# A change to a kernel

A Trainium2 kernel in raw Bass. Each change is traced through the code before it is run; then its result is given, and at the end why.

## The inputs

From the reference program:

~~~python
D_MODEL = 1024
BATCH = 1
SEQ = 256
DEPTH = 2
GRID_W = 64
CTX_LEN = 256
N_EVEN = (DEPTH + 1) // 2
N_ODD = DEPTH // 2
EPS = 1e-6
GLA_HEADS = 4
GLA_DK = D_MODEL // 16
GLA_DV = D_MODEL // 8
GLA_RANK = 16
GLA_TAU = 16.0
GLA_CHUNK = 64
ML_HEADS = 4
ML_D = D_MODEL // 8
ML_CONV = 3
ML_CHUNK = 64
D_INNER = 2 * D_MODEL
SSD_HEADDIM = 64
SSD_HEADS = D_INNER // SSD_HEADDIM
SSD_GROUPS = 4
SSD_HPG = SSD_HEADS // SSD_GROUPS
SSD_STATE = 128
SSD_CONV = 3
SSD_CHUNK = 128
D_FF = 2816
FFN_CONV = 3
GLA_QK = GLA_HEADS * GLA_DK
GLA_V = GLA_HEADS * GLA_DV
ML_W = ML_HEADS * ML_D
EVEN_SIZES = (GLA_QK, GLA_QK, GLA_V, GLA_V, ML_W, ML_W, ML_W, ML_W, 4 * ML_HEADS)
EVEN_IN = sum(EVEN_SIZES)
SSD_BC = SSD_GROUPS * SSD_STATE
SSD_CONV_CH = D_INNER + 2 * SSD_BC
ODD_SIZES = (D_INNER, SSD_CONV_CH, 2 * SSD_HEADS)
ODD_IN = sum(ODD_SIZES)
DEPTH_2 = 1
HEAD_DIM = 64
BRANCH_WIDTH = D_MODEL // 2
N_BRANCHES = 4
Q_BLOCK = 128
FOX_HEADS = BRANCH_WIDTH // HEAD_DIM
LRU_BLOCKS = 8
def setup_inputs(seed=0):
    out = dict(first_inputs(seed))
    for name, value in second_inputs(seed + 1).items():
        if name != "x":
            out[name + "_2"] = value
    return out
def setup_inputs(seed=0):
    import zlib
    import numpy as np
    out = dict(_drawn_inputs(seed))
    spreads = {}
    factors = {'norm_ffn_g': 2.996,
     'ffn_conv_b': 6.872,
     'gla_ab': 7.436,
     'ml_conv_b': 8.0,
     'gla_norm_g': 7.282,
     'ml_norm_g': 3.371,
     'ssd_conv_b': 6.172,
     'ssd_d': 6.419,
     'ssd_norm_g': 3.463,
     'b_forget_2': 21.368,
     'qn_a_2': 8.0,
     'kn_a_2': 8.0,
     'conv_b_2': 5.325,
     'b_rg_a_2': 180.331,
     'b_rg_x_2': 62.397,
     'qn_c_2': 8.0,
     'kn_c_2': 8.0,
     'cmp_pos_2': 29.034,
     'ln_v_g_2': 7.893,
     'b_spatial_2': 2.904}
    for name, (base, spread) in spreads.items():
        noise = np.random.default_rng([zlib.crc32(name.encode()), seed]).standard_normal(out[name].shape)
        drawn = base * np.exp(spread * noise) if base else spread * noise
        out[name] = jnp.asarray(drawn.astype(out[name].dtype))
    for name, factor in factors.items():
        out[name] = (out[name] * factor).astype(out[name].dtype)
    return out
~~~

## The kernel

This version passes the check below. Parts that the changes do not touch are left out, as marked.

~~~python
from contextlib import ExitStack, contextmanager
import numpy as np
import concourse.bass as bass
from concourse import mybir
F32 = mybir.dt.float32
F32R = mybir.dt.float32r
BF16 = mybir.dt.bfloat16
I32 = mybir.dt.int32
ALU = mybir.AluOpType
ACT = mybir.ActivationFunctionType
AX = mybir.AxisListType
P = 128
D = 1024
KD = D // P
CTX, LAT = 256, 256
T = CTX + LAT
TT = T // P
# ... lines 18 to 27 left out
MH, MD = 4, 128
# ... lines 29 to 35 left out
CB, CS = 32, 16
# ... lines 37 to 87 left out
class Count:
    def __init__(self, sem):
        self.sem, self.base, self.total = sem, 0, 0
    def up(self, n=1):
        self.total += n
        return self.sem, n
    def at(self, n):
        return self.sem, self.base + n
    def now(self):
        return self.sem, self.total
class Kit:
# ... lines 99 to 115 left out
        self.bank = ctx.enter_context(nc.psum_tensor("banks", [P, BANKS, 512], F32))
# ... lines 117 to 136 left out
    def stage_end(self):
        for s in self.pool:
            s.base = s.total
# ... lines 140 to 172 left out
def rsqrt(act, link, out, total, eps, scale):
    link(act.activation(out, total, ACT.Ln, bias=eps, scale=scale))
    return act.activation(out, out, ACT.Exp, scale=-0.5)
# ... lines 176 to 192 left out
def token_products(K, tile, width_h, tokens, width, cols=None):
# ... lines 194 to 202 left out
def run_products(K, rounds, low_on="dve", mods=None):
    with K.scope():
        _run_products(K, rounds, low_on, mods)
def _run_products(K, rounds, low_on, mods):
# ... lines 207 to 222 left out
    done0 = K.done.total
# ... lines 224 to 229 left out
    for i in range(n_blocks):
        K.low_done[low_on].total += 1
# ... lines 232 to 235 left out
    with nc.Block() as block:
# ... lines 237 to 269 left out
        def high_part(act, i):
# ... lines 271 to 273 left out
            act.activation(w_hi[:, (part0 + i) % PARTS, :], K.ring[:, PLACE[first + i] % RING, :],
                           ACT.Copy).then_inc(*K.high_done.up())
# ... lines 276 to 281 left out
        def _(act):
# ... lines 283 to 289 left out
            for e, it in enumerate(items):
# ... lines 291 to 310 left out
                act.activation(raw[:, i % RAW, 0:c.n], bank[:, 0:c.n], ACT.Copy).then_inc(*free_act.up())
# ... lines 312 to 357 left out
class Modulator:
    def __init__(self, K, cond):
        self.K, self.cond = K, cond
        self.unread = K.take(2, D, dtype=BF16)
        self.planned = K.mod_done.total
# ... lines 363 to 366 left out
    def block(self, dve, place, b):
        K = self.K
        layer, j = divmod(b - FIRST_TILE["mod0"] // TPB, 48)
        wait_loaded(K, dve, place)
        for c in range(2):
            if K.mod_done.total >= 2:
                dve.wait_ge(K.mod_done.sem, K.mod_done.total - 1)
# ... lines 374 to 376 left out
        K = self.K
# ... lines 378 to 413 left out
        def empty(dve, link, bank, n=n):
# ... lines 415 to 425 left out
def normalise(K, t0, gain, shift_scale=None, into_x=False):
    with K.scope():
        _normalise(K, t0, gain, shift_scale, into_x)
def _normalise(K, t0, gain, shift_scale, into_x):
# ... lines 430 to 433 left out
    with nc.Block() as block:
        @block.scalar
        def _(act):
# ... lines 437 to 445 left out
            def high_part(k):
                act.wait_ge(*(whole if shift_scale else normed).at(k + 1))
                act.activation(K.h_parts(n, k)[0], out[:, k, :], ACT.Copy).then_inc(*high.up())
# ... lines 449 to 491 left out
def split(K, pairs):
    (high,) = K.counts(1)
    with K.nc.Block() as block:
        @block.scalar
        def _(act):
            for whole, hi, lo in pairs:
                act.activation(hi, whole, ACT.Copy).then_inc(*high.up())
# ... lines 499 to 545 left out
def feed_forward(K, layer, t0, mods=None):
    n = T - t0
    normalise(K, t0, f"ffn_g{layer}", (layer, 24, 32))
    with K.scope():
# ... lines 550 to 552 left out
        for j in range(KF):
            for half in range(2):
                c = half * KF + j
# ... lines 556 to 561 left out
                conv = Conv(n, K.col(f"conv_w{layer}", 4 * 44 + c), K.col(f"conv_b{layer}", c),
                            conv_taps_ffn(lambda tap, c=c: K.col(f"conv_w{layer}", tap * 44 + c), t0 == 0),
                            finish if half else None, post if half else None)
                rounds.append([Item(tile_products(first + (2 * j + half) * KD, KD, lambda k: K.h_parts(n, k), n),
# ... lines 566 to 588 left out
def even_mixer(K, cond_top, a2):
# ... lines 590 to 597 left out
    split(K, [(f[name][:, j, :], *K.h_parts(T, base + j)) for name, base in (("gg", 0), ("mq", 4)) for j in range(4)])
    run_products(K, residual_items(K, "even_out", KD, lambda k: K.h_parts(T, k), 0,
                                   lambda m, which: K.mod[:, 0, 16 + m, which:which + 1]))
def even_features(K):
    f = {}
    f["gq"], f["gk"], f["gg"] = K.take(2, T), K.take(2, T), K.take(4, T)
    f["mq"], f["mk"] = K.take(4, T), K.take(4, T)
    f["gv"], f["mv"], f["mo"] = K.take(TT, GW), K.take(TT, MH, MD + 1), K.take(TT, GW)
    f["low"], f["li"], f["lf"] = K.take(T), K.take(T), K.take(T)
    return f, K.take(4, T)
def even_projection(K, f, a2, modulator):
# ... lines 609 to 612 left out
    def put(dest, func, scale=1.0):
        return lambda act, bank: act.activation(dest, bank[0:dest.shape[0], :], func, scale=scale)
    for name, n, func, scale in (("gq", 2, ACT.Copy, GK ** -0.5), ("gk", 2, ACT.Copy, 1.0), ("gg", 4, ACT.Silu, 1.0)):
# ... lines 616 to 618 left out
    for name, base in (("mq", 0), ("mk", 4)):
# ... lines 620 to 627 left out
    for name in ("gv", "mv", "mo"):
        groups = token_products(K, tile, T, range(TT), GW)
        def empty(i, name=name):
            if name == "mv":
                return lambda act, bank: act.activation(f["mv"][:, i, :, 0:MD],
                                                        bank.rearrange("p (h v) -> p h v", v=MD), ACT.Copy)
            return put(f[name][:, i, :], ACT.Sigmoid if name == "mo" else ACT.Copy)
        rounds.append([Item(g, empty(i)) for i, g in enumerate(groups)])
        tile += 4 * KD
    for dest, m, bias in ((f["low"], 48, None), (f["li"], 36, "ml_li_b"), (f["lf"], 36, "ml_lf_b")):
        def empty(act, bank, dest=dest, m=m, bias=bias):
            if bias is None:
                return act.activation(dest[0:m, :], bank[0:m, :], ACT.Copy)
# ... lines 641 to 645 left out
    with K.nc.Block() as block:
# ... lines 647 to 651 left out
        def _(pool):
            pool.memset(f["mv"][:, :, :, MD:MD + 1], 1.0)
    K.stage_end()
def gla_decays(K, f, a2, la, masks):
# ... lines 656 to 659 left out
    with nc.Block() as block:
        @block.gpsimd
        def _(pool):
            link = Link(pool, pool_step)
            for l in range(1, GLEVELS + 1):
                size, half = 1 << l, 1 << (l - 1)
                n = P // size
                for s_from in (half, 0):
                    m = masks[:, l - 1, :].rearrange("p (b w) -> p b w", w=size)[:, :, half - s_from:size - s_from]
                    link(pool.memset(m, 1.0))
                    link(pool.affine_select(out=m, in_=m, compare_op=ALU.is_ge, fill=0.0, base=-s_from,
                                            pattern=[[-size, n], [0, half]], channel_multiplier=1))
                    link(pool.affine_select(out=m, in_=m, compare_op=ALU.is_ge, fill=0.0, base=s_from + half - 1,
                                            pattern=[[size, n], [0, half]], channel_multiplier=-1))
# ... lines 674 to 690 left out
        def _(dve):
# ... lines 692 to 695 left out
            for d in range(2):
                for pair in range(2):
                    for c in range(TT):
# ... lines 699 to 704 left out
def gla(K, f, cum, masks):
# ... lines 706 to 709 left out
    att = K.take(2, TT, 2, P)
    state = K.take(dp, 3, P)
    cend = K.take(dp, TT)
    kend = factor[:, (GLEVELS + 1) % NF, :, :, :].rearrange("p i a t -> p (i a) t")
    kend_t = factor[:, GLEVELS % NF, :, :, :].rearrange("p i a (c t) -> p (i a) c t", c=TT)
    distances, exps, made, scored, taken, vector_step, pool_step, scalar_step = K.counts(8)
    with nc.Block() as block:
        @block.gpsimd
        def _(pool):
            for l in range(1, GLEVELS + 1):
                size, half = 1 << l, 1 << (l - 1)
                if l > NF:
                    pool.wait_ge(*scored.at(4 * (l - NF + 1)))
# ... lines 723 to 725 left out
                early, late = slice(0, half), slice(half, size)
                f_mid, b_mid = (v.broadcast_to([P, n, half]) for v in (fwd[:, :, half - 1:half], bwd[:, :, half:half + 1]))
# ... lines 728 to 731 left out
            pool.wait_ge(*scored.at(4 * (GLEVELS - NF + 2)))
            for d in range(2):
# ... lines 734 to 736 left out
                ins = pool.tensor_tensor(o, view[:, :, at:at + 1].broadcast_to([P, 2 * TT, P]), view, ALU.subtract)
            ins.then_inc(*distances.up())
        @block.vector
        def _(dve):
            n_bank = 0
            def take_scores(l):
                nonlocal n_bank
                for i in range(4):
                    n_bank += 1
                    dve.wait_ge(*scored.at(n_bank))
# ... lines 747 to 783 left out
        def _(pe):
            n = 0
            def scores(q, k):
                nonlocal n
                for i in range(4):
                    if n >= BANKS:
                        pe.wait_ge(*taken.at(n - BANKS + 1))
                    r = slice(GK * (i % 2), GK * (i % 2) + GK)
                    for j in range(4):
                        c, pair = 2 * (i // 2) + j // 2, j % 2
                        mm = pe.matmul(K.bank[:, n % BANKS, j * P:j * P + P], k[r, pair, c * P:c * P + P],
                                       q[r, pair, c * P:c * P + P], start=True, stop=True)
                    mm.then_inc(*scored.up())
                    n += 1
            scores(f["gq"], f["gk"])
            for l in range(1, GLEVELS + 1):
                pe.wait_ge(*made.at(l))
                scores(factor[:, l % NF, 0, :, :], factor[:, l % NF, 1, :, :])
# ... lines 802 to 805 left out
def gla_states(K, f, ke, kend_t, cend, state):
    nc = K.nc
    turned, kept, summed, updated = K.counts(4)
    with nc.Block() as block:
        @block.tensor
        def _(pe):
            for i in range(4):
                for c in range(TT):
                    mm = pe.transpose(K.bank[:, i, c * P:c * P + P], ke[:, i, c * P:c * P + P], K.ident[:])
                mm.then_inc(*turned.up())
            for step in range(3):
                for i in range(4):
                    c = CHUNK_ORDER[i // 2][step]
                    if step == 0:
                        pe.wait_ge(*kept.at(i + 1))
# ... lines 821 to 828 left out
        def _(act):
            for i in range(4):
                act.wait_ge(*turned.at(i + 1))
                act.activation(kend_t[:, i, :, :], K.bank[:, i, :].rearrange("p (c k) -> p c k", k=P),
                               ACT.Copy).then_inc(*kept.up())
# ... lines 834 to 846 left out
def gla_outputs(K, f, att, qc, state, spare, unread):
# ... lines 848 to 851 left out
    ss, rt = K.take(TT, GH), K.take(TT, GH)
    def bank(c, h):
        return K.bank[:, 4 * (h % 2) + c, (h // 2) * GV:(h // 2) * GV + GV]
    with nc.Block() as block:
        @block.tensor
        def _(pe):
            for c in range(TT):
# ... lines 859 to 870 left out
            for c in range(TT):
# ... lines 872 to 876 left out
        def _(act):
            for c in range(TT):
# ... lines 879 to 886 left out
        def _(dve):
# ... lines 888 to 890 left out
            for c in range(TT):
                for e in range(2):
                    ins = dve.tensor_tensor(on[:, c, :].rearrange("p (h v) -> p h v", v=GV)[:, e:GH:2, :],
                                            K.bank[:, 4 * e + c, 0:2 * GV].rearrange("p (h v) -> p h v", v=GV),
                                            last(rt[:, c, e:GH:2], GV), ALU.mult)
                ins.then_inc(*scaled.up())
            for c in range(TT):
                dve.wait_ge(*turned.at(c + 1))
                for h in range(GH):
                    dve.scalar_tensor_tensor(f["gg"][:, h, c * P:c * P + P], K.bank[:, c, h * P:h * P + P],
                                             K.col("gla_norm", h), f["gg"][:, h, c * P:c * P + P], ALU.mult, ALU.mult)
    K.stage_end()
def mlstm_key_tiles(d):
    if d == 0:
        return [(s, [(s, TT)]) for s in range(TT)]
    return [(0, [(0, 1), (2, 4)]), (1, [(0, 4)]), (2, [(2, 3)]), (3, [(2, 4)])]
def mlstm_gates(K, f, peak, parts, gcol, ecol):
    nc = K.nc
    R = 36
    li, lf = f["li"][0:R, :], f["lf"][0:R, :]
    e, run, em = (K.take(T)[0:R, :] for _ in range(3))
    step_a, step_v, logged, peaks, ems = K.counts(5)
    ones_r, spread_rows = K.take(T), K.take(T)
    with nc.Block() as block:
        @block.gpsimd
        def _(pool):
            pool.memset(ones_r, 1.0).then_inc(*peaks.up())
            pool.memset(run, 0.0).then_inc(*peaks.up())
            pool.memset(peak, 0.0).then_inc(*peaks.up())
            pool.memset(spread_rows, 0.0).then_inc(*peaks.up())
        @block.scalar
        def _(act):
            link = Link(act, step_a)
            link(act.activation(e, lf, ACT.Abs))
            link(act.activation(e, e, ACT.Exp, scale=-1.0))
            act.activation(e, e, ACT.Ln, bias=K.small[0:R, 1:2], scale=1.0).then_inc(*logged.up())
            act.wait_ge(*ems.at(1))
            act.activation(em, em, ACT.Exp, scale=-1.0)
        @block.vector
        def _(dve):
            link = Link(dve, step_v)
            dve.wait_ge(*logged.at(1))
            link(dve.scalar_tensor_tensor(e, lf, 0.0, e, ALU.min, ALU.subtract))
            dve.wait_ge(*peaks.at(4))
            def scans(out, data0, src, op0, op1):
                link(dve.tensor_tensor_scan(out[0:4, :], data0(0, slice(0, T)), src[0:4, :], 0.0, op0, op1))
                b = slice(32, 36)
                link(dve.tensor_tensor_scan(out[b, 0:CTX][:, ::-1], data0(32, slice(0, CTX))[:, ::-1],
                                            src[b, 0:CTX][:, ::-1], 0.0, op0, op1))
                link(dve.tensor_tensor_scan(out[b, CTX:T][:, ::-1], data0(32, slice(CTX, T))[:, ::-1],
                                            src[b, CTX:T][:, ::-1], out[b, 0:1], op0, op1))
            scans(run, lambda r, c: ones_r[r:r + 4, c], e, ALU.mult, ALU.add)
            link(dve.tensor_tensor(li, li, run, ALU.subtract))
            scans(peak, lambda r, c: li[r:r + 4, c], li, ALU.max, ALU.max)
            dve.tensor_tensor(em, run, peak, ALU.add).then_inc(*ems.up())
            link(dve.tensor_copy(parts, spread_rows))
            link(dve.tensor_copy(parts[0:R, :], peak))
            dve.tensor_tensor(parts[64:64 + R, :], peak, parts[0:R, :].bitcast(F32), ALU.subtract)
    K.stage_end()
    turned, = K.counts(1)
    with nc.Block() as block:
        @block.tensor
        def _(pe):
            for c in range(TT):
                pe.transpose(K.bank[:, 0, c * R:c * R + R], li[:, c * P:c * P + P], K.ident[0:R, 0:R])
                mm = pe.transpose(K.bank[:, 1, c * R:c * R + R], em[:, c * P:c * P + P], K.ident[0:R, 0:R])
            mm.then_inc(*turned.up())
        @block.scalar
        def _(act):
            act.wait_ge(*turned.at(1))
            act.activation(gcol.rearrange("p c r -> p (c r)"), K.bank[:, 0, 0:TT * R], ACT.Copy, scale=-1.0)
            act.activation(ecol.rearrange("p c r -> p (c r)"), K.bank[:, 1, 0:TT * R], ACT.Copy)
    K.stage_end()
def mlstm(K, f):
    nc = K.nc
    R = 36
    gcol, ecol = K.take(TT, R), K.take(TT, R)
    parts, pick = K.take(T, dtype=F32R), K.take(64, dtype=F32R)
    with K.scope():
        mlstm_gates(K, f, K.take(T)[0:R, :], parts, gcol, ecol)
    NW = 3
    W = K.take(NW, TT, T)
    qk = K.take(2, TT, T)
# ... lines 974 to 989 stand in the diff
                h, d = u // 2, u % 2
                if u >= 2:
                    pe.wait_ge(*eased.at(u - 1))
# ... lines 993 to 999 stand in the diff
            for u in range(UNITS):
# ... lines 1001 to 1025 stand in the diff
                    for a, b in ranges:
                        w = W[:, u % NW, s, a * P:b * P]
                        ins = dve.tensor_tensor(w, w, qk[:, h % 2, s, a * P:b * P], ALU.mult)
                link(ins)
                diagonal = W[:, u % NW, :, :].rearrange("p s (c t) -> p (s c) t", t=P)[:, 0:TT * TT:TT + 1, :]
                tri = K.tri_b if d else K.tri_f
                dve.tensor_tensor(diagonal, diagonal, mid(tri[:], TT), ALU.mult).then_inc(*weighted.up())
            def divide(u):
                h, d = u // 2, u % 2
# ... lines 1035 to 1048 stand in the diff
                    else:
                        ins = dve.scalar_tensor_tensor(acc, o, dn[:, t:t + 1], acc, ALU.mult, ALU.add)
                ins.then_inc(*unit_done.up())
                dve.wait_ge(*unit_done.now())
            dve.tensor_copy(pick[0:64, :], K.ident[0:64, 0:64])
            dve.tensor_copy(pick[64:P, :], K.ident[64:P, 64:P]).then_inc(*picks.up())
            for u in range(UNITS):
                weigh(u)
                if u:
                    divide(u - 1)
# ... lines 1059 to 1069 stand in the diff
                act.wait_ge(*raised.at(u + 1))
                if u >= NW:
                    act.wait_ge(*made.at(u - NW + 1))
                tiles = mlstm_key_tiles(d)
                for s, ranges in tiles:
                    for a, b in ranges:
                        ins = act.activation(W[:, u % NW, s, a * P:b * P], K.bank[:, PEAK[u % 2], a * P:b * P], ACT.Relu,
# ... lines 1077 to 1083 stand in the diff
                act.wait_ge(*eased.at(u + 1))
                tiles = mlstm_key_tiles(d)
                for s, ranges in tiles:
                    for a, b in ranges:
                        w = W[:, u % NW, s, a * P:b * P]
# ... lines 1089 to 1097 stand in the diff
    ss, rt = K.take(TT, MH), K.take(TT, MH)
    with nc.Block() as block:
        @block.vector
        def _(dve):
            link = Link(dve, vector_step)
            dve.tensor_tensor(hacc, hacc, f["mo"], ALU.mult).then_inc(*gatedh.up())
            dve.wait_ge(*rooted.at(1))
            link(dve.reciprocal(rt, rt))
            for c in range(TT):
                v = hacc[:, c, :].rearrange("p (h v) -> p h v", v=MD)
                dve.tensor_tensor(v, v, last(rt[:, c, :], MD), ALU.mult).then_inc(*scaled.up())
            for c in range(TT):
                dve.wait_ge(*turned.at(c + 1))
                for h in range(MH):
                    dve.tensor_scalar(f["mq"][:, h, c * P:c * P + P], K.bank[:, c, h * P:h * P + P],
                                      K.col("ml_norm", h), None, ALU.mult)
        @block.scalar
        def _(act):
            act.wait_ge(*gatedh.at(1))
            for c in range(TT):
                for h in range(MH):
                    ins = act.activation(squares[:, MH * c + h, :], hacc[:, c, h * MD:h * MD + MD], ACT.Square,
                                         accum_out=ss[:, c, h:h + 1])
            ins.then_inc(*squared.up())
            act.wait_ge(*squared.at(1))
            act.activation(rt, ss, ACT.Sqrt, bias=K.small[:, 0:1], scale=1.0 / MD).then_inc(*rooted.up())
        @block.tensor
        def _(pe):
            for c in range(TT):
                pe.wait_ge(*scaled.at(c + 1))
                for h in range(MH):
                    mm = pe.transpose(K.bank[:, c, h * P:h * P + P], hacc[:, c, h * MD:h * MD + MD], K.ident[:])
                mm.then_inc(*turned.up())
    K.stage_end()
def log1p_small(link, dve, e, t, w, w2):
    link(dve.tensor_scalar(t, e, 2.0, None, ALU.add))
    link(dve.reciprocal(t, t))
    link(dve.tensor_tensor(w, e, t, ALU.mult))
    link(dve.tensor_tensor(w2, w, w, ALU.mult))
    link(dve.tensor_scalar(t, w2, 1.0 / 17.0, None, ALU.mult))
    for n in (15, 13, 11, 9, 7, 5, 3):
        link(dve.scalar_tensor_tensor(t, t, 1.0 / n, w2, ALU.add, ALU.mult))
    link(dve.scalar_tensor_tensor(t, t, 1.0, w, ALU.add, ALU.mult))
    link(dve.tensor_scalar(e, t, 2.0, None, ALU.mult))
def odd_mixer(K):
    with K.scope():
        zs, xl, xc = K.take(KI, LAT), K.take(KI, LAT), K.take(KI, CTX)
        bt, ct, dt = K.take(SG, T), K.take(SG, LAT), K.take(T)[0:64, :]
        ssd_projection(K, zs, xl, xc, bt, ct, dt)
        cum, dcol = K.take(T)[0:64, :], K.take(8, 64)
        with K.scope():
            ssd_steps(K, dt, cum, dcol)
        xt, bs, state = K.take(TT, SI), K.take(LT, SG, SN), K.take(2, SI)
        ssd_turn(K, xc, xl, bt, xt, bs)
        wx = xc.rearrange("p a t -> p (a t)").rearrange("p (c x) -> p c x", c=2)
        ssd_context(K, wx, xt, bs, dcol, state)
        cb = xt[:, 0:2, :].rearrange("p c x -> p (c x)")[:, 0:2 * SG * 3 * P]
        spare = (bs.rearrange("p c g n -> p (c g n)"), xt[:, 0:2, :].rearrange("p c x -> p (c x)")[:, 2 * SG * 3 * P:])
        cb = cb.rearrange("p (d g b t) -> p d g b t", d=2, g=SG, b=3)
        with K.scope():
            ssd_latent(K, xl, xt[:, LT:TT, :], wx, bt, ct, cb, state, cum, dcol, spare)
        ssd_combine(K, xl, zs, xc)
        split(K, [(xl[:, c, :], *K.h_parts(LAT, c)) for c in range(KI)])
    run_products(K, residual_items(K, "ssd_out", KI, lambda k: K.h_parts(LAT, k), CTX,
                                   lambda m, which: K.mod[:, 1, 16 + m, which:which + 1]))
def ssd_projection(K, zs, xl, xc, bt, ct, dt):
    first = FIRST_TILE["ssd_in"]
    rounds, tile = [], first
    for c in range(24):
        n = T if c < 20 else LAT
        def finish(act, acc, c=c):
            if c < 16:
                act.activation(xc[:, c, :], acc[:, 0:CTX], ACT.Silu)
                return act.activation(xl[:, c, :], acc[:, CTX:T], ACT.Silu)
            return act.activation(bt[:, c - 16, :] if c < 20 else ct[:, c - 20, :], acc, ACT.Silu)
        conv = Conv(n, K.col("ssd_conv_w", 24 + c), K.col("ssd_conv_b", c),
                    conv_taps_1d(lambda tap, c=c: K.col("ssd_conv_w", tap * 24 + c), n // 256), finish)
        rounds.append([Item(tile_products(tile, KD, lambda k, n=n: K.h_parts(T, k, T - n, T), n), None, "act", conv)])
        tile += KD
    for c in range(KI):
# ... lines 1178 to 1231 left out
def ssd_turn(K, xc, xl, bt, xt, bs):
    nc = K.nc
    turned, kept = K.counts(2)
    jobs = []
    for c in range(TT):
# ... lines 1237 to 1241 left out
    with nc.Block() as block:
        @block.tensor
        def _(pe):
            for j, (src, _d) in enumerate(jobs):
                if j >= BANKS:
                    pe.wait_ge(*kept.at(j - BANKS + 1))
# ... lines 1248 to 1251 left out
        def _(act):
            for j, (_s, dest) in enumerate(jobs):
                act.wait_ge(*turned.at(j + 1))
                act.activation(dest, K.bank[:, j % BANKS, :], ACT.Copy).then_inc(*kept.up())
    K.stage_end()
def ssd_context(K, wx, xt, bs, dcol, state):
    nc = K.nc
    weighted, summed = K.counts(2)
    with nc.Block() as block:
# ... lines 1261 to 1279 left out
        def _(act):
            for i in range(2 * SG):
                act.wait_ge(*summed.at(i + 1))
                act.activation(state[:, i // SG, (i % SG) * 512:(i % SG) * 512 + 512], K.bank[:, i, :], ACT.Copy)
    K.stage_end()
def ssd_latent(K, xl, xf, xb, bt, ct, cb, state, cum, dcol, spare):
# ... lines 1286 to 1308 left out
    NW, NX, NY, AHEAD = 6, 5, 3, 2
# ... lines 1310 to 1450 left out
IN2 = [("qa", 4, "Copy"), ("ka", 4, "Copy"), ("qc", 4, "Copy"), ("kd", 4, "Copy"), ("xb", 4, "Copy"), ("kc", 1, "Copy"),
       ("vc", 1, "Copy"), ("ud", 4, "Gelu"), ("ga", 4, "Silu"), ("gb", 4, "Silu"), ("gc", 4, "Silu"), ("gd", 4, "Silu"),
# ... lines 1453 to 1478 left out
        self.K = K
        self.rg, self.spatial, self.spatial_b, self.ln = K.take(2, KB, P), K.take(8, P), K.take(P), K.take(BW)
    def load(self, sync):
        K = self.K
# ... lines 1483 to 1508 left out
def project2(K, f):
    first = FIRST_TILE["in2"]
    rounds, tile = [], first
    func_of = {"Copy": ACT.Copy, "Gelu": ACT.Gelu, "Silu": ACT.Silu, "Sigmoid": ACT.Sigmoid}
# ... lines 1513 to 1518 left out
    for name, n, func in IN2:
        if name == "ud":
            token_round("va", BW, ACT.Copy)
            tile += 4 * KD
            token_round("vs", 256, ACT.Copy)
# ... lines 1524 to 1537 left out
def qk_norms(K, f):
# ... lines 1539 to 1542 left out
    with nc.Block() as block:
# ... lines 1544 to 1553 left out
        def _(pe):
            for i in range(4):
                pe.wait_ge(*squared.at(i + 1))
                for half in range(2):
                    mm = pe.matmul(K.bank[:, 2 * i + half, :], K.head_ones[:],
                                   sq[:, i, 2 * half:2 * half + 2, :].rearrange("p a t -> p (a t)"), start=True, stop=True)
# ... lines 1560 to 1597 left out
def attention(K, q, k, v, addmask, row_bias, o, sums, gate, add):
# ... lines 1599 to 1605 left out
    scored, masked, negated, exped, turned, kept, used, finished, vector_step = K.counts(9)
    SCORE, TURN, OUT, N_SCORE, AHEAD = 0, 4, 6, 4, 3
    with nc.Block() as block:
        @block.tensor
        def _(pe):
            def score(u):
# ... lines 1612 to 1620 left out
                mm.then_inc(*scored.up())
            def turn(u):
                t, h = units[u]
                pe.wait_ge(*exped.at(u + 1))
                if u >= 2:
                    pe.wait_ge(*kept.at(u - 1))
# ... lines 1627 to 1629 left out
            def weigh(u):
                t, h = units[u]
                pe.wait_ge(*kept.at(u + 1))
                for c in range(t + 1):
                    mm = pe.matmul(K.bank[:, OUT + t, h * HD:h * HD + HD], pt[:, u % NP, c, :], v(c, h),
# ... lines 1635 to 1645 left out
        def _(dve):
            link = Link(dve, vector_step)
            for u, (t, h) in enumerate(units):
                n = (t + 1) * P
                w = s[:, u % NS, 0:n]
                dve.wait_ge(*scored.at(u + 1))
# ... lines 1652 to 1659 left out
            for t in range(LT):
# ... lines 1661 to 1665 left out
                link(dve.tensor_tensor(dest.rearrange("p (h v) -> p h v", v=HD),
                                       K.bank[:, OUT + t, :].rearrange("p (h v) -> p h v", v=HD),
# ... lines 1668 to 1671 left out
        def _(act):
            n = len(units)
            def keep(u):
                t, h = units[u]
                act.wait_ge(*turned.at(u + 1))
                if u >= NP:
                    act.wait_ge(*used.at(u - NP + 1))
                act.activation(pt[:, u % NP, 0:t + 1, :].rearrange("p c t -> p (c t)"),
                               K.bank[:, TURN + u % 2, 0:(t + 1) * P], ACT.Copy).then_inc(*kept.up())
            for u, (t, h) in enumerate(units):
# ... lines 1682 to 1685 left out
                if u:
                    keep(u - 1)
            keep(n - 1)
# ... lines 1689 to 1705 left out
def compressed_attention(K, f, o, sums, side):
# ... lines 1707 to 1719 left out
    with nc.Block() as block:
        @block.sync
        def _(sync):
            for i, name in enumerate(("kc", "vc")):
                for half in range(2):
                    sync.dma_start(swapped[HD * half:HD * half + HD, i, :],
                                   f[name][HD - HD * half:P - HD * half, 0, :]).then_inc(*loads.up(16))
# ... lines 1727 to 1736 left out
        def _(dve):
            link = Link(dve, vector_step)
            for own in (True, False):
                if not own:
                    dve.wait_ge(*loads.at(64))
                for i, name in enumerate(("kc", "vc")):
                    for odd in range(2):
# ... lines 1744 to 1746 left out
                        for a in range(2):
                            half = slice(a * CS // 2, a * CS // 2 + CS // 2)
                            dve.tensor_tensor(tb[r, i, half, g, :], src[:, :, odd, a:a + NC], last(pos[:, half, odd], NC),
# ... lines 1750 to 1793 left out
    scored, shifted, exped, ready, turned, kept, made, vector_step = K.counts(8)
    live = prob[:, :, :, 0:NC]
    with nc.Block() as block:
        @block.tensor
        def _(pe):
            for t in range(LT):
# ... lines 1800 to 1803 left out
                mm.then_inc(*scored.up())
# ... lines 1805 to 1810 left out
            for t in range(LT):
                pe.wait_ge(*kept.at(t + 1))
# ... lines 1813 to 1817 left out
        def _(dve):
            link = Link(dve, vector_step)
            for t in range(LT):
                dve.wait_ge(*scored.at(t + 1))
# ... lines 1822 to 1840 left out
        def _(act):
# ... lines 1842 to 1844 left out
            for t in range(LT):
                act.wait_ge(*turned.at(t + 1))
                act.activation(turned_p[:, t, :, :].rearrange("p g t -> p (g t)"), K.bank[:, 4 + t, 0:2 * P],
                               ACT.Copy).then_inc(*kept.up())
# ... lines 1849 to 1963 left out
def merge(K, f, out):
# ... lines 1965 to 1967 left out
    with K.scope():
        tmp, total = K.take(LAT), K.take(LAT)
# ... lines 1970 to 1972 left out
        for n in range(KD):
            for b in range(4):
                def empty(dve, link, bank, n=n, b=b):
                    if b == 0:
                        return dve.tensor_tensor(total, bank[:, 0:LAT], f["mg"][:, b * KD + n, :], ALU.mult)
                    link(dve.tensor_tensor(tmp, bank[:, 0:LAT], f["mg"][:, b * KD + n, :], ALU.mult))
                    ins = dve.tensor_tensor(total, total, tmp, ALU.add)
                    if b == 3:
                        link(ins)
                        link(dve.tensor_copy(merged_hi[:, n, :], total))
                        ins = dve.tensor_tensor(merged_lo[:, n, :], total, merged_hi[:, n, :].bitcast(F32), ALU.subtract)
# ... lines 1984 to 1997 left out
        K = Kit(nc, ctx, dram)
# ... lines 1999 to 2025 left out
def lay_out(v):
# ... lines 2027 to 2030 left out
        up = v["ffn_w_up"][l]
# ... lines 2032 to 2035 left out
    gq, gk, gv, gg, mq, mk, mv, mo, mg = np.split(w, np.cumsum([256, 256, 512, 512, 512, 512, 512, 512]), axis=1)
# ... lines 2037 to 2040 left out
    parts["even_in"] = [feature_tiles(x) for x in (gq, gk, gg, mq, mk)] + [token_tiles(x) for x in (gv, mv, mo)] + \
# ... lines 2042 to 2134 left out
~~~

## The check

Each version is built for the chip and then run in the instruction-level simulator with its race detector on. The run must end, and the outputs must be finite and agree with the reference within bounds. A version can fail by a data race, a semaphore race, a deadlock, NaN or inf, wrong values, a read of memory that it has not written, or a refusal by the build. The simulator fills memory that was never written with NaN and refuses most reads of bytes that still belong to an earlier tile.

## Change 1, to the kernel above

~~~diff
--- before.py
+++ after.py
@@ -974,16 +974,17 @@
     hacc = K.take(TT, GW)
     den = K.take(2, TT)
     raised, scored, kept, eased, exped, weighted, made, unit_done, picks, vector_step = K.counts(10)
-    PEAK, QK, OUT = (0, 7), 1, 5
+    PEAK, QK, OUT = (0, 7), 1, (3, 5)
     UNITS = 2 * MH
     with nc.Block() as block:
         @block.tensor
         def _(pe):
-            def scores(h):
-                if h:
-                    pe.wait_ge(*kept.at(h))
-                for s in range(TT):
-                    mm = pe.matmul(K.bank[:, QK + s, :], f["mk"][:, h, s * P:s * P + P], f["mq"][:, h, :],
+            def scores(h, half):
+                if h or half:
+                    pe.wait_ge(*kept.at(2 * h + half))
+                for i in range(2):
+                    s = 2 * half + i
+                    mm = pe.matmul(K.bank[:, QK + i, :], f["mk"][:, h, s * P:s * P + P], f["mq"][:, h, :],
                                    start=True, stop=True)
                 mm.then_inc(*scored.up())
             def spread(u):
@@ -993,7 +994,8 @@
                 r = h + 32 * d
                 pe.matmul(K.bank[:, PEAK[u % 2], :], pick[:, r:r + 1].broadcast_to([P, P]), parts,
                           start=True, stop=True).then_inc(*raised.up())
-            scores(0)
+            scores(0, 0)
+            scores(0, 1)
             pe.wait_ge(*picks.at(1))
             spread(0)
             spread(1)
@@ -1001,25 +1003,27 @@
                 h, d = u // 2, u % 2
                 if u + 2 < UNITS:
                     spread(u + 2)
+                if d == 1 and h + 1 < MH:
+                    scores(h + 1, 1)
                 pe.wait_ge(*weighted.at(u + 1))
-                if u:
-                    pe.wait_ge(*unit_done.at(u))
+                if u >= 2:
+                    pe.wait_ge(*unit_done.at(u - 1))
                 tiles = mlstm_key_tiles(d)
                 for t in range(TT):
                     seen = [s for s, ranges in tiles if any(a <= t < b for a, b in ranges)]
-                    o = K.bank[:, OUT + t // 2, (t % 2) * 256:(t % 2) * 256 + MD + 1]
+                    o = K.bank[:, OUT[u % 2] + t // 2, (t % 2) * 256:(t % 2) * 256 + MD + 1]
                     for j, s in enumerate(seen):
                         mm = pe.matmul(o, W[:, u % NW, s, t * P:t * P + P], f["mv"][:, s, h, :],
                                        start=(j == 0), stop=(j == len(seen) - 1))
                 mm.then_inc(*made.up())
                 if d == 0 and h + 1 < MH:
-                    scores(h + 1)
+                    scores(h + 1, 0)
         @block.vector
         def _(dve):
             link = Link(dve, vector_step)
             def weigh(u):
                 h, d = u // 2, u % 2
-                dve.wait_ge(*kept.at(h + 1))
+                dve.wait_ge(*kept.at(2 * h + 2))
                 dve.wait_ge(*exped.at(u + 1))
                 tiles = mlstm_key_tiles(d)
                 for s, ranges in tiles:
@@ -1035,14 +1039,14 @@
                 r = h + 32 * d
                 dve.wait_ge(*made.at(u + 1))
                 dn = den[:, u % 2, :]
-                total = K.bank[:, OUT:OUT + 2, :].rearrange("p b (u x) -> p b u x", x=256)[:, :, :, MD]
+                total = K.bank[:, OUT[u % 2]:OUT[u % 2] + 2, :].rearrange("p b (u x) -> p b u x", x=256)[:, :, :, MD]
                 floor = ecol[:, :, r].rearrange("p (b u) -> p b u", u=2)
                 dn2 = dn.rearrange("p (b u) -> p b u", u=2)
                 link(dve.scalar_tensor_tensor(dn2, total, -1.0, floor, ALU.mult, ALU.max))
                 link(dve.tensor_tensor(dn2, total, dn2, ALU.max))
                 link(dve.reciprocal(dn, dn))
                 for t in range(TT):
-                    o = K.bank[:, OUT + t // 2, (t % 2) * 256:(t % 2) * 256 + MD]
+                    o = K.bank[:, OUT[u % 2] + t // 2, (t % 2) * 256:(t % 2) * 256 + MD]
                     acc = hacc[:, t, h * MD:h * MD + MD]
                     if d == 0:
                         ins = dve.tensor_scalar(acc, o, dn[:, t:t + 1], None, ALU.mult)
@@ -1059,11 +1063,12 @@
             divide(UNITS - 1)
         @block.scalar
         def _(act):
-            def keep(h):
-                act.wait_ge(*scored.at(h + 1))
+            def keep(h, half):
+                act.wait_ge(*scored.at(2 * h + half + 1))
                 if h >= 2:
                     act.wait_ge(*weighted.at(2 * h - 2))
-                act.activation(qk[:, h % 2, :, :], K.bank[:, QK:QK + TT, :], ACT.Copy, scale=MD ** -0.5).then_inc(*kept.up())
+                act.activation(qk[:, h % 2, 2 * half:2 * half + 2, :], K.bank[:, QK:QK + 2, :], ACT.Copy,
+                               scale=MD ** -0.5).then_inc(*kept.up())
             def ease(u):
                 h, d = u // 2, u % 2
                 r = h + 32 * d
@@ -1077,7 +1082,8 @@
                                              bias=gcol[:, s, r:r + 1], scale=1.0)
                 ins.then_inc(*eased.up())
             ease(0)
-            keep(0)
+            keep(0, 0)
+            keep(0, 1)
             ease(1)
             for u in range(UNITS):
                 h, d = u // 2, u % 2
@@ -1089,9 +1095,11 @@
                         ins = act.activation(w, w, ACT.Exp, scale=-1.0)
                 ins.then_inc(*exped.up())
                 if d == 1 and h + 1 < MH:
-                    keep(h + 1)
+                    keep(h + 1, 0)
                 if u + 2 < UNITS:
                     ease(u + 2)
+                if d == 1 and h + 1 < MH:
+                    keep(h + 1, 1)
     K.stage_end()
     gatedh, squared, rooted, scaled, turned, vector_step = K.counts(6)
     squares = W[:, 0:2, :, :].rearrange("p u s t -> p (u s t)").rearrange("p (i v) -> p i v", v=MD)
~~~

### Trace

1. The hunks in order.
   - Hunk 1: `OUT` becomes `(3, 5)`. `scores(h)` becomes `scores(h, half)`, two key tiles into banks 1 and 2, with a wait on `kept.at(2 * h + half)` when `h or half`.
   - Hunk 2: the opening `scores(0)` becomes `scores(0, 0)` and `scores(0, 1)`, ahead of the wait on `picks` and of `spread(0)`.
   - Hunk 3: on the tensor queue, `scores(h + 1, 1)` is added after `spread(u + 2)` on odd units. The wait on `unit_done` loosens to `at(u - 1)` for u >= 2. Outputs go to `OUT[u % 2] + t // 2`. The unit's tail issues `scores(h + 1, 0)`. `weigh` waits for `kept.at(2 * h + 2)`.
   - Hunk 4: `divide` reads the alternating output banks.
   - Hunk 5: `keep(h, half)` waits for `scored.at(2 * h + half + 1)` and copies two banks into half of `qk[:, h % 2]`.
   - Hunk 6: the scalar prologue becomes `ease(0)`, `keep(0, 0)`, `keep(0, 1)`, `ease(1)`.
   - Hunk 7: in the unit loop, `keep(h + 1, 0)` stays before `ease(u + 2)` and `keep(h + 1, 1)` follows it.

2. Bank map. `PEAK` takes 0 and 7, `QK` takes 1 and 2, even units write 3 and 4, odd units 5 and 6. These are eight disjoint banks. Within one output bank, t = 0 and t = 1 lie at columns 0 and 256, each MD + 1 = 129 wide, so the last column is 384 and fits in 512. Each accumulation over `seen` ends before the next t starts, so a `start` of the second group clears no open sum. The layout closes.

3. Reuse of output banks. Unit 2 writes banks 3 and 4 again. It waits on `unit_done.at(1)`, which `ins.then_inc(*unit_done.up())` gives at the end of `divide(0)`. Unit 7 waits for `at(6)`, the end of `divide(5)`. Those are the last readers of the same pair, and increments on the engine instruction fire on completion, as the Trainium skill's PSUM page states. `total` and `o` in `divide` use the same `OUT[u % 2]`. Closed.

4. Counts of `scored` and `kept`. Score calls run in the order (0,0), (0,1), (1,0), (1,1) and so on, so half `half` of head h is increment 2h + half + 1, which is what `keep` waits for. A score with index 2h + half reuses banks 1 and 2 after `kept` reaches 2h + half, which is the copy of the preceding half. `weigh` of head h needs both halves, 2h + 2. With four heads each total reaches 8. The numbers agree.

5. Reuse of `qk`. `keep(2, half)` writes slot 0 and waits on `weighted.at(2)`, that is units 0 and 1, both of head 0. `keep(3, half)` waits on `weighted.at(4)`. Both halves carry the wait. Copies are `[P, 2, T]` on both sides, from PSUM on the scalar engine into SBUF, which that engine may do. Closed.

6. Does the prologue get past its waits? The tensor queue begins:
   - `scores(0, 0)`: h = 0, half = 0, no wait; two matmuls; `scored` = 1.
   - `scores(0, 1)`: `if h or half` is true, so `pe.wait_ge(*kept.at(2 * h + half))` waits for `kept` >= 1 above its base.
   - after that, `pe.wait_ge(*picks.at(1))`, `spread(0)`, `spread(1)`.

   `raised` is incremented only by `start=True, stop=True).then_inc(*raised.up())` inside `spread`, so `raised` stays at its base until the queue is past `scores(0, 1)`.

7. Who brings `kept` to 1? Only `keep`, on the scalar queue: `scale=MD ** -0.5).then_inc(*kept.up())`. The first statement in the scalar prologue is `ease(0)`, and `keep(0, 0)` comes after it. Inside `ease`, after `r = h + 32 * d`, stands `act.wait_ge(*raised.at(u + 1))`, for u = 0 a wait for `raised` >= 1. The `if u >= NW` wait does not apply at u = 0.

8. The two are put side by side.
   - Tensor queue: stopped at `kept` >= 1, with `spread(0)` behind it.
   - Scalar queue: stopped at `raised` >= 1, with `keep(0, 0)` behind it.

   `spread(0)` is the first instruction that raises `raised`; `keep(0, 0)` is the first that raises `kept`. Each lies behind the wait for the other.

9. Could either wait be met already? `at(n)` returns `self.base + n`, and `stage_end` sets `s.base = s.total`, so an earlier stage's increments do not count towards it. The counts taken by `K.counts(10)` are distinct names in one tuple. Lines of `counts` are left out, but a wait for base + 1 on a counter whose only increments here are behind the stop cannot pass by the printed lines.

10. Could a queue slip past its wait? The Trainium skill's tensor engine page lets only LDWEIGHTS be pulled ahead of in-flight MATMULs, while MATMULs keep program order, so `spread(0)` does not run before the second half's matmuls. The scalar queue is strict FIFO by the same page, so `keep(0, 0)` does not pass `ease(0)`. The vector engine does its two `pick` copies and then stops in `weigh(0)` at `kept.at(2)`. It gives `picks`, which neither stopped queue is standing at. No third queue breaks the cycle.

11. Was the cycle there before? Formerly `scores(0)` had no wait, since `if h` was false and all four tiles had banks 1 to 4. `spread(0)` followed, `ease(0)` passed, and `keep(0)` came after. The new wait in the second half is what closes the cycle.

12. The steady loop, briefly. At u = 1 the tensor queue issues `spread(3)` before `scores(1, 1)`, which waits for `kept` >= 3. The scalar queue runs `keep(1, 0)` before `ease(3)`; `keep(1, 0)` needs `scored` >= 3, issued at the end of unit 0. `ease(3)` needs `raised` >= 4, from `spread(3)` already passed, and `made` >= 1. Then `keep(1, 1)` finds `scored` >= 4. No cycle is found there; the last trip, u = 7, issues neither a score nor a spread. The fault is confined to the prologue.

13. Weighing. Banks, counts and slot reuse hold up; no race shows in the printed lines. The prologue cycle is met on every schedule, before any output matmul of this stage is issued: `scores(0, 1)` waits for `keep(0, 0)`, which is behind `ease(0)`, which waits for `spread(0)`, which is behind `scores(0, 1)`. The forecast is a deadlock in the first trips of `mlstm`.

Verdict before the run: it deadlocks (chance of passing: 2 in 100).

### Result

The version deadlocked.

~~~text
DeadlockException: Deadlock detected!
simulate(): machine quiescent with 54 timeline(s) still parked — deadlock:
  core 0 I-2712: parked on SemWait { wait: SyncWait { sync_type: semaphore, id: 151, ant_name: Some("stage_signal37"), wait_mode: sem_ge_imm, wait_value: Some(49), wait_reg: None }, receive_overhead_ns: 29 }
  core 0 I-2846: parked on SemWait { wait: SyncWait { sync_type: semaphore, id: 151, ant_name: Some("stage_signal37"), wait_mode: sem_ge_imm, wait_value: Some(50), wait_reg: None }, receive_overhead_ns: 11 }
  core 0 I-3012: parked on SemWait { wait: SyncWait { sync_type: semaphore, id: 153, ant_name: Some("stage_signal39"), wait_mode: sem_ge_imm, wait_value: Some(92), wait_reg: None }, receive_overhead_ns: 8 }
[cut]
~~~

## Trying a fix

Step 8 found this fault. `stage_signal37` is likely `kept`, base 48: 49 is the tensor queue's `kept.at(1)`, 50 the vector queue's `kept.at(2)`. `stage_signal39` at 92 is likely `raised.at(1)` in `ease(0)`. `keep(0, 0)` must precede that wait; `scores(0, 0)` already feeds it.

~~~diff
--- before.py
+++ after.py
@@ -1082,6 +1082,6 @@
                                              bias=gcol[:, s, r:r + 1], scale=1.0)
                 ins.then_inc(*eased.up())
+            keep(0, 0)
             ease(0)
-            keep(0, 0)
             keep(0, 1)
             ease(1)
~~~

`keep(0, 0)` needs only `scored` at 1, which `scores(0, 0)` gives without a wait. `kept` at 1 frees `scores(0, 1)`, then `spread(0)` frees `ease(0)`, and `keep(0, 1)` brings `kept` to 2 for `weigh(0)`. Every count and the space total stay as they were. The risk is a fault later in the unit loop that the deadlock hid; recounting the waits through u = 7 finds no cycle, and bank and slot reuse is guarded. Chance of passing: 91 in 100.

The patched version passed the check.

The run confirms that the order `keep(0, 0)`, `ease(0)`, `keep(0, 1)` breaks the cycle and that the later waits complete; the patched version was not run on a chip. The patch cures the fault and keeps the whole change; the first `ease` now waits behind a copy. The cause's "must precede" is too strong: moving `scores(0, 1)` below `spread(0)` would also break the cycle. The signal names rest on left-out lines.

## Why change 1 failed

The deciding rule is that each queue keeps its waits and increments in program order, so an increment behind an unmet wait cannot come. The order is read from the code; the Trainium skill gives strict FIFO for ScalarE and program order for MATMULs. A chip would hang too: unsatisfiable semaphore waits are a listed cause of hangs (not run).

The trace in hindsight. The forecast of a deadlock was right. Steps 6 to 8 decided it, and step 10 closed the way out by queue order. Step 4's counts (eight for `scored` and for `kept`) and step 12's trip at u = 1 (`kept` >= 3, `raised` >= 4) recount correctly. The patched version keeps all other lines and passed, which supports for the simulator the bank map, output reuse, `qk` reuse and steady loop of steps 2 to 5 and 12.

To carry over. When a change adds a wait, as here where two halves of one unit of work reuse the same PSUM banks, check that the engine which must satisfy it does not first wait, in its own queue order, for something queued behind the new wait, directly or through other queues.
